# A change to a kernel

A Trainium2 kernel in raw Bass. Each change is traced through the code before it is run; then its result is given, and at the end why.

## The inputs

From the reference program:

~~~python
D_MODEL = 1024
BATCH = 1
SEQ = 256
DEPTH = 1
D_MIX = D_MODEL
D_ATT = D_MIX // 2
ATT_HEAD_DIM = 64
ATT_HEADS = D_ATT // ATT_HEAD_DIM
D_MLSTM = D_MIX - D_ATT
MLSTM_HEADS = 4
MLSTM_HEAD_DIM = D_MLSTM // MLSTM_HEADS
IN_WIDTH = 3 * D_ATT + 4 * D_MLSTM + 2 * MLSTM_HEADS
MOBA_BLOCK = 256
MOBA_TOPK = 3
MOBA_Q_CHUNK = 32
ROPE_THETA = 10000.0
MLSTM_CHUNK = 128
CONV_WIDTH = 4
N_GROUPS = 4
EXPERTS_PER_GROUP = 8
N_EXPERTS = N_GROUPS * EXPERTS_PER_GROUP
TOP_K_EXPERTS = 2
D_EXPERT = 512
MOE_BLOCK_ROWS = 256
NORM_EPS = 1e-6
NEG_INF = -1e30
DEPTH_2 = 2
N_MEM = 256
EPS = 1e-6
SEQ_WIDTH = 2 * D_MODEL
XA_HEADS = 4
XA_HEAD_DIM = D_MODEL // XA_HEADS
XA_WIDTH = XA_HEADS * XA_HEAD_DIM
MIX_WIDTH = SEQ_WIDTH + XA_WIDTH
GLA_HEADS = 4
GLA_DK = (D_MODEL // 2) // GLA_HEADS
GLA_DV = SEQ_WIDTH // GLA_HEADS
GLA_RANK = 16
GLA_TAU = 16.0
GLA_CHUNK = 64
S5_GROUP = 16
S5_GROUPS = SEQ_WIDTH // S5_GROUP
S5_STATE = 64
S5_CHUNK = 128
S5_DT_MIN = 1e-3
S5_DT_MAX = 1e-1
def setup_inputs(seed=0):
    out = dict(first_inputs(seed))
    for name, value in second_inputs(seed + 1).items():
        if name != "x":
            out[name + "_2"] = value
    return out
def setup_inputs(seed=0):
    import zlib
    import numpy as np
    out = dict(_drawn_inputs(seed))
    spreads = {}
    factors = {'norm1_g': 5.428,
     'conv_b': 8.0,
     'attn_out_g': 7.101,
     'mlstm_out_g': 8.0,
     'norm2_g': 3.912,
     'b_rg': 8.0,
     'b_re': 7.808,
     'norm_w_2': 3.109,
     'mem_norm_w_2': 8.0,
     'gla_gate_bias_2': 2.916,
     'gla_out_norm_w_2': 6.811,
     's5_lam_re_2': 200.0,
     's5_b_glu_2': 64.0,
     'final_norm_w_2': 22.489,
     's5_lam_im_2': 25.304,
     's5_log_step_2': 27.68,
     's5_b_re_2': 35.664,
     's5_b_im_2': 35.544,
     's5_c_re_2': 35.08,
     's5_c_im_2': 35.136}
    for name, (base, spread) in spreads.items():
        noise = np.random.default_rng([zlib.crc32(name.encode()), seed]).standard_normal(out[name].shape)
        drawn = base * np.exp(spread * noise) if base else spread * noise
        out[name] = jnp.asarray(drawn.astype(out[name].dtype))
    for name, factor in factors.items():
        out[name] = (out[name] * factor).astype(out[name].dtype)
    return out
~~~

## The kernel

This version passes the check below. Parts that the changes do not touch are left out, as marked.

~~~python
from contextlib import ExitStack
import numpy as np
import concourse.bass as bass
from concourse import mybir
F32 = mybir.dt.float32
F32R = mybir.dt.float32r
BF16 = mybir.dt.bfloat16
I32 = mybir.dt.int32
U32 = mybir.dt.uint32
ALU = mybir.AluOpType
ACT = mybir.ActivationFunctionType
AX = mybir.AxisListType.X
P = 128
# ... lines 14 to 20 left out
RING = 3
TILE = 4096
PI = 3.1415925
TWO_PI = 2.0 * np.pi
# ... lines 25 to 28 left out
FRONT = ("A0", "A2", "A1", "A3", "Q", "K", "V", "U0", "A4", "U1", "A5", "VM", "OM", "A6", "A7", "M0", "A8", "A9",
# ... lines 30 to 32 left out
T_END_FIRST = len(FRONT)
T_GLA = T_END_FIRST + 1
T_GLA_OUT = T_GLA + 14
T_S5 = T_GLA_OUT + 6
# ... lines 37 to 64 left out
class Core:
    def __init__(self, nc, ctx, dram):
        self.nc, self.ctx, self.dram = nc, ctx, dram
        self.ring = self.sb("ring", [P, RING, TILE])
# ... lines 69 to 71 left out
        self.hT = self.sb("hT", [P, KD, TOK])
# ... lines 73 to 79 left out
        self.landed = [self.sem(f"weights_landed_{j}") for j in range(RING)]
        self.tile_done = self.sem("tile_done")
        self.stage_sems = []
    def sb(self, name, shape, dt=F32, ctx=None):
        return (ctx or self.ctx).enter_context(self.nc.sbuf_tensor(name, shape, dt))
    def sem(self, name):
        if self.stage_sems is None:
            return self.ctx.enter_context(self.nc.semaphore(name))
        self.stage_sems.append(self.nc.alloc_semaphore(name))
        return self.stage_sems[-1]
# ... lines 90 to 113 left out
def bc(ap, axis, n):
    ap = ap.unsqueeze(axis)
    shape = list(ap.shape)
    shape[axis] = n
    return ap.broadcast_to(shape)
def stream(k, sp, used_from, used_to):
    n0, n1 = used_from + RING, min(used_to + RING, T_END)
    def load(n, j):
        sp.wait_ge(k.tile_done, n - (RING - 1))
        sp.dma_start(k.ring[:, j, :], k.dram["weights"][n]).then_inc(k.landed[j], 16)
    body = (n1 - n0) // RING
    if body > 1:
        with sp.Fori(0, body) as i:
            for j in range(RING):
                sp.wait_ge(k.tile_done, i * RING + (n0 + j - (RING - 1)))
                sp.dma_start(k.ring[:, (n0 + j) % RING, :],
                             k.dram["weights"][bass.ds(i * RING + (n0 + j), 1)].rearrange("a p n -> (a p) n")
                             ).then_inc(k.landed[(n0 + j) % RING], 16)
        n0 += body * RING
    for n in range(n0, n1):
        load(n, n % RING)
# ... lines 135 to 144 left out
def range_reduce(dve, r, n, ang):
    dve.tensor_scalar(n, ang, 1.0 / TWO_PI, ROUND, ALU.mult, ALU.add)
    dve.drain()
    dve.tensor_scalar(n, n, -ROUND, None, ALU.add)
    dve.drain()
    dve.scalar_tensor_tensor(out=r, in0=n, scalar=-TWO_PI_A, in1=ang, op0=ALU.mult, op1=ALU.add)
    dve.drain()
    dve.scalar_tensor_tensor(out=r, in0=n, scalar=-TWO_PI_B, in1=r, op0=ALU.mult, op1=ALU.add)
    dve.drain()
    dve.scalar_tensor_tensor(out=r, in0=n, scalar=-TWO_PI_C, in1=r, op0=ALU.mult, op1=ALU.add)
    dve.drain()
    return dve.tensor_scalar(r, r, PI, -PI, ALU.min, ALU.max)
def quarter_turn(dve, r, n, angle):
    dve.tensor_scalar(n, angle, PI / 2, -TWO_PI, ALU.is_gt, ALU.mult)
    dve.tensor_scalar(r, angle, float(np.pi / 2), None, ALU.add)
    dve.drain()
    dve.tensor_tensor(r, r, n, ALU.add)
    dve.drain()
    return dve.tensor_scalar(r, r, PI, -PI, ALU.min, ALU.max)
class TwoBanks:
# ... lines 165 to 182 left out
    def full(self, p):
        if self.tile(p) is not None:
            return self.k.tile_done, self.tile(p) + 1
# ... lines 186 to 218 left out
        last = pe.matmul(banks.bank(p)[:, f:f + 1], part[:, f * P:(f + 1) * P], k.c("quarters")[:, 0:1],
                         start=True, stop=True)
# ... lines 221 to 226 left out
def stage_mix(k, a):
    nc, d = k.nc, k.dram
    with ExitStack() as ctx:
        sb = lambda n, s, dt=F32: k.sb(n, s, dt, ctx=ctx)
# ... lines 231 to 245 left out
        ang, red, redc, turns = (r1[:, 1024 + 64 * i:1088 + 64 * i].rearrange("p (t n) -> p t n", t=TT) for i in range(4))
# ... lines 247 to 282 left out
        with nc.Block() as block:
            @block.sync
            def _(sp):
# ... lines 286 to 308 left out
            def _(pe):
# ... lines 310 to 460 left out
            def _(act):
# ... lines 462 to 550 left out
            def _(pool):
                pool.memset(q4[:], 0.0).then_inc(q4_zeroed, 1)
                pool.wait_ge(x_summed, TT)
                rsqrt_mean(k, pool, rstd_x[:], ss_x[:], D).then_inc(x_rstd_ready, 1)
                pool.wait_ge(mem_summed, TT)
                rsqrt_mean(k, pool, rstd_m[:], ss_m[:], D).then_inc(mem_rstd_ready, 1)
                for i, (heads, width) in enumerate(((slice(0, 8), 64), (slice(8, 12), 128))):
                    pool.wait_ge(squares, i + 1)
                    pool.tensor_scalar(hr[:, :, heads], hs[:, :, heads], 1.0 / width, EPS, ALU.mult, ALU.add)
                    pool.drain()
                    for t in range(TT):
                        last = pool.tensor_tensor(out=hr[:, t, heads], in0=hr[:, t, heads],
                                                  in1=k.c("minus_half")[:, heads], op=ALU.pow)
                    last.then_inc(rstd_ready, 1)
            @block.vector
            def _(dve):
# ... lines 567 to 809 left out
def load_expert(k, sp, a, e, j):
    for h in range(2):
        at = slice(h * TILE // 2, (h + 1) * TILE // 2)
        ring = a["ring2"] if e == 0 else k.ring
        sp.dma_start(ring[:, j, at], k.dram["experts"][3 * e + j][:, at]).then_inc(a["expert_landed"][e][j][h], 16)
def stage_route(k, a):
    with ExitStack() as ctx:
        sb = lambda name, s, dt=F32: k.sb(name, s, dt, ctx=ctx)
# ... lines 818 to 836 left out
        with k.nc.Block() as block:
            @block.sync
            def _(sp):
# ... lines 840 to 857 left out
            def _(pe):
# ... lines 859 to 900 left out
            def _(pool):
                pool.memset(a["y"][:], 0.0)
                pool.memset(a["selT"][:], 0.0)
                pool.drain()
                pool.sem_inc(zeroed, 1)
                pool.wait_ge(summed, TT)
                rsqrt_mean(k, pool, rstd[:], ss[:], D).then_inc(rstd_ready, 1)
            @block.scalar
            def _(act):
# ... lines 910 to 932 left out
            def _(dve):
# ... lines 934 to 1020 left out
def stage_experts(k, a):
    S2, HALF = 2 * SLOTS, TILE // 2
    with ExitStack() as ctx:
        sb = lambda name, s, dt=F32: k.sb(name, s, dt, ctx=ctx)
# ... lines 1025 to 1032 left out
        landed, rings = a["expert_landed"], (a["ring2"], k.ring)
# ... lines 1034 to 1042 left out
        with k.nc.Block() as block:
            @block.sync
            def _(sp):
                n_pass = passes(sp)
                def load(b, step, tile):
                    for j in range(3):
                        sp.wait_ge(done, step * 3 + (j + 1 + DONE0))
                        for h in range(2):
                            at = slice(h * HALF, (h + 1) * HALF)
                            sp.dma_start(rings[b][:, j, at], tile(j)[:, at]).then_inc(landed[b][j][h], 16)
# ... lines 1053 to 1065 left out
            def _(pe):
# ... lines 1067 to 1131 left out
            def _(act):
                n_pass = passes(act)
                with act.Fori(0, n_pass) as p:
                    with act.Fori(0, N_EXP // 2) as i:
                        for b in range(2):
                            s = p * N_EXP + i * 2 + b
                            act.wait_ge(done, s * 3 + (2 + DONE0))
                            act.activation(gate[:], h_ps[lower, :], ACT.Silu).then_inc(silu_done, 1)
                            act.wait_ge(selT_done, s + 2)
                            act.copy(selT[:, b, :], selT_ps).then_inc(selT_ready, 1)
                            act.wait_ge(act_turned, s + 1)
                            act.copy(act_t[:], actT_ps).then_inc(act_t_ready, 1)
                            act.wait_ge(done, s * 3 + (3 + DONE0))
                            act.copy(y[:], y_ps).then_inc(y_ready, 1)
            @block.vector
            def _(dve):
# ... lines 1148 to 1176 left out
def stage_first_end(k, a):
    with ExitStack() as ctx:
# ... lines 1179 to 1186 left out
        with k.nc.Block() as block:
            @block.vector
            def _(dve):
# ... lines 1190 to 1209 left out
            def _(act):
                for t in range(TT):
                    for i, (sem, src, junk) in enumerate(((x_ready, k.x, sq), (xg_ready, xg, sq_g))):
                        act.wait_ge(sem, t + 1)
                        act.activation(junk[:, t], src[:, t], ACT.Square, accum_out=ss[:, t, i:i + 1]).then_inc(summed, 1)
                for t in range(TT):
                    act.wait_ge(*((half_done, 1) if t == 0 else (k.tile_done, T_END_FIRST + 1)))
                    act.activation(a["vm"][:, t, 512:1024], k.ps[:, 6 + t, :], ACT.Copy).then_inc(vm_out, 1)
            @block.gpsimd
            def _(pool):
                for t in range(TT):
                    pool.wait_ge(summed, 2 * t + 1)
                    mean, tiny, both, turn_by, keep_by = (stat[:, t, i:i + 1] for i in range(5))
                    pool.tensor_scalar(mean, ss[:, t, 0:1], 1.0 / D, EPS, ALU.mult, ALU.add)
                    pool.drain()
                    pool.tensor_scalar(tiny, mean, EPS, None, ALU.mult)
                    pool.tensor_tensor(out=keep_by, in0=mean, in1=k.c("minus_half")[:, 0:1], op=ALU.pow)
                    pool.wait_ge(summed, 2 * t + 2)
                    pool.tensor_scalar(both, ss[:, t, 1:2], 1.0 / D, None, ALU.mult)
                    pool.drain()
                    pool.tensor_tensor(both, both, tiny, ALU.add)
                    pool.drain()
                    pool.tensor_tensor(out=turn_by, in0=both, in1=k.c("minus_half")[:, 0:1], op=ALU.pow
                                       ).then_inc(rstd_ready, 1)
            @block.tensor
            def _(pe):
                k.wait_tile(pe, T_END_FIRST)
                w = k.slot(T_END_FIRST)
                def memory_half(t, kks):
                    for kk in kks:
                        last = pe.matmul(k.ps[:, 6 + t, :], k.memT[:, kk, t * P:(t + 1) * P], w[:, kk, :],
                                         start=(kk == 0), stop=(kk == KD - 1), skip_group_check=True)
                    return last
                memory_half(0, range(KD)).then_inc(half_done, 1)
                memory_half(1, range(KD // 2))
                for t in range(TT):
                    pe.wait_ge(scaled, t + 1)
                    for f in range(KD):
                        last = pe.transpose(tps[:, t, f // 4, f % 4], xn[:, t, f * P:(f + 1) * P], k.c("ident"))
                        if f % 4 == 3:
                            last.then_inc(turned, 1)
                memory_half(1, range(KD // 2, KD)).then_inc(k.tile_done, 1)
# ... lines 1252 to 1274 left out
class Strassen:
# ... lines 1276 to 1283 left out
    def sum_weights(self, eng, i):
        n = self.first + i
        b11, b12, b21, b22 = self.weights_of(i)
        t1, t2, t4 = self.weight_sums[i % 2]
        eng.wait_ge(self.k.landed[n % RING], 16 * (n // RING + 1))
        if i >= self.fresh:
            eng.wait_ge(self.k.tile_done, n - 1)
# ... lines 1291 to 1295 left out
        eng.tensor_tensor(t4, b21, t2, ALU.subtract).then_inc(self.weights_ready, 1)
    def factors(self, i, rows, row_sums):
# ... lines 1298 to 1300 left out
        t1, t2, t4 = self.weight_sums[i % 2]
# ... lines 1302 to 1312 left out
class GateTiles(Strassen):
    def __init__(self, k, rows, row_sums, weight_sums, ctx):
        super().__init__(k, "glu", T_GLU, weight_sums, 2)
        self.rows, self.row_sums = rows, row_sums
        self.rows_ready, self.bank_done, self.bank_read, self.gate_summed = (
            k.sem(f"glu_{n}") for n in ("rows_ready", "bank_done", "bank_read", "summed"))
# ... lines 1319 to 1326 left out
    def pe_tile(self, pe, i):
# ... lines 1328 to 1332 left out
        for p in self.PRODUCTS:
# ... lines 1334 to 1340 left out
            if p == self.PRODUCTS[-1]:
                last.then_inc(k.tile_done, 1)
# ... lines 1343 to 1362 left out
    def dve_last_bank(self, dve, n):
        c11, c12, _c21, _c22 = self.quarters_of(n)
        dve.wait_ge(self.k.tile_done, self.first + 2 * n + 2)
# ... lines 1366 to 1368 left out
        dve.sem_inc(self.gate_summed, 1)
# ... lines 1370 to 1375 left out
class TokenTiles(Strassen):
    def __init__(self, k, name, first, src, row_sums, weight_sums, quarters, spare):
# ... lines 1378 to 1380 left out
        (self.rows_ready, self.part_done, self.p1_out, self.c11_out, self.u2_out, self.c22_out, self.rest_out) = (
            k.sem(f"{name}_{n}") for n in ("rows_ready", "part_done", "p1_out", "c11_out", "u2_out", "c22_out", "rest_out"))
# ... lines 1383 to 1406 left out
    def pe_second(self, pe, i):
# ... lines 1408 to 1410 left out
        self.pe_products(pe, i, 1, ("p4", "p3"), False).then_inc(self.k.tile_done, 1)
# ... lines 1412 to 1426 left out
    def dve_rest(self, dve, i):
        _c11, c12, c21, _c22 = self.quarters(i)
        dve.wait_ge(self.k.tile_done, self.first + i + 1)
# ... lines 1430 to 1432 left out
class OutProjection(Strassen):
    def __init__(self, k, name, first, zT, bases, row_sums, weight_sums, ctx, fresh=2, sq=None):
# ... lines 1435 to 1437 left out
        self.rows_ready = [k.sem(f"{name}_out_rows_ready_{kb}") for kb in range(3)]
        self.bank_done = k.sem(f"{name}_out_bank_done")
        self.added = k.sem(f"{name}_out_added")
        self.summed = k.sem(f"{name}_out_squared")
# ... lines 1442 to 1445 left out
        self.rstd_ready = k.sem(f"{name}_out_rstd_ready")
# ... lines 1447 to 1459 left out
    def pe_tile(self, pe, i, products=Strassen.PRODUCTS):
# ... lines 1461 to 1466 left out
        for p in products:
# ... lines 1468 to 1472 left out
            if p == self.PRODUCTS[-1]:
                last.then_inc(k.tile_done, 1)
            elif self.ends(i) and p in ("p6", "p7", "p4"):
                last.then_inc(self.bank_done, 1)
    def dve_add(self, dve, n):
        x11, x12, x21, x22 = (self.k.x[:, t, n * 512 + TOK * h:n * 512 + TOK * h + TOK] for t in range(TT) for h in range(2))
        v, add = self.part[:], lambda x, y: dve.tensor_tensor(x, x, y, ALU.add)
# ... lines 1480 to 1498 left out
        dve.wait_ge(self.k.tile_done, self.first + max(i for i in range(6) if self.order[i][0] == n) + 1)
        add(x12, self.sum_of(n, "p3"))
        add(x11, self.sum_of(n, "p2")).then_inc(self.added, 1)
    def act_squares(self, act, n):
        for j, t in enumerate((1, 0)):
            act.wait_ge(self.added, 2 * n + j + 1)
            act.activation(self.sq[:], self.k.x[:, t, n * 512:(n + 1) * 512], ACT.Square,
                           accum_out=self.ss[:, t, n:n + 1]).then_inc(self.summed, 1)
            act.drain()
# ... lines 1508 to 1514 left out
def stage_gla_layer(k, a):
    with ExitStack() as ctx:
        sb = lambda n, s: k.sb(n, s, ctx=ctx)
# ... lines 1518 to 1525 left out
        decay, ss, rstd, junk = sb("decay", [P, 16]), sb("o_ss", [P, 8]), sb("o_rstd", [P, 8]), sb("o_sq", [P, 512])
# ... lines 1527 to 1530 left out
        lr, li, ls, th, red, redc, t1, t2, ar, ai = (sb(f"s5_{x}", [P, 64]) for x in (
# ... lines 1532 to 1537 stand in the diff
        small = pieces(qT[:], P) + pieces(kT[:], P) + pieces(endT[:].rearrange("p h t s -> p (h t) s"), P)
        small += [k.row("gla_bias").rearrange("p (k n) -> p k n", k=4)] + pieces(xqT[:], P)
        large = pieces(state[:], TOK) + pieces(eq[:], TOK) + pieces(qk[:], TOK) + pieces(ek[:], TOK)
        out = OutProjection(k, "gla", T_GLA_OUT, zT, (0, 4), (small[0:3], small[3:6], small[6:9]), (large[0:3], large[3:6]),
# ... lines 1542 to 1545 left out
        tiles = TokenTiles(k, "gla_tm", T_GLA, k.hT, pieces(xqT[:], P),
# ... lines 1547 to 1554 left out
        (low_in, half_done, z_silu, out_dve, out_act, r_done, rT_ready, g_pre, abs_ready, log_ready, g_ready, cum_done, exp_done,
         dec_ready, turned, qkT_ready, att_done, att_ready, upd_done, state_ready, tile_out, o_ready, o_copied, summed,
         rstd_ready, gated, o_turned, z_ready, scored, max_ready, xa_exp_done, p_ready, p_turned, pT_ready,
         xa_out) = (k.sem(n) for n in names)
        lam_in, dt_ready, args_ready, trig_ready, ab_ready, ab_turned, ab_copied, ab_out, s5_scaled, s5_turned = (
            k.sem(x) for x in ("lam_in", "dt_ready", "s5_args_ready", "s5_trig_ready", "s5_ab_ready", "s5_ab_turned",
# ... lines 1561 to 1574 left out
        def wait_half(engine, i):
            if i % 2:
                engine.wait_ge(k.tile_done, T_GLA + i // 2 + 1)
# ... lines 1578 to 1581 left out
        endT_ps = k.ps[:, 4, :].rearrange("p (h t s) -> p h t s", h=4, t=TT)
        cross_ps = k.ps[0:64, 0, :].rearrange("p (i s) -> p i s", i=8)
# ... lines 1584 to 1596 stand in the diff
                    m, h = T_GLA + i // 2, i % 2
                    if h == 0:
# ... lines 1599 to 1604 left out
                    if i < 2:
                        for kk in range(KD):
                            last = pe.matmul(bank, k.hT[:, kk, h * P:(h + 1) * P], w[:, kk, :],
# ... lines 1608 to 1613 left out
                    last.then_inc(k.tile_done if h else half_done, 1)
# ... lines 1615 to 1726 left out
                last.then_inc(xa_out, 1)
# ... lines 1728 to 1732 left out
                pe.wait_ge(ab_ready, 1)
                pe.wait_ge(out.added, 2)
                pe.transpose(k.ps[:, 0, 0:P], ab[:].rearrange("p c n -> p (c n)"), k.c("ident")).then_inc(ab_turned, 1)
# ... lines 1736 to 1744 left out
            def _(act):
# ... lines 1746 to 1763 left out
                act.activation(decay[:], k.ps[:, 0, 0:16], ACT.Exp).then_inc(exp_done, 1)
# ... lines 1765 to 1776 left out
                for i in range(6, TM_END):
                    silu(i)
                    if i < 8:
# ... lines 1780 to 1785 stand in the diff
                for i in range(8):
# ... lines 1787 to 1799 stand in the diff
                act.dma_start(k.dram["s5_ab_rows"].rearrange("c n p -> (c n) p"), ab_T[:]).then_inc(ab_out, 16)
                out.act_squares(act, 1)
            @block.gpsimd
            def _(pool):
                for i in range(1, TM_END):
# ... lines 1805 to 1810 stand in the diff
                def take(i):
# ... lines 1812 to 1820 left out
                dve.tensor_tensor(g, two(0), bc(k.row("gla_bias"), 1, TT), ALU.add)
# ... lines 1822 to 1888 left out
                dve.wait_ge(rstd_ready, 1)
# ... lines 1890 to 1895 stand in the diff
                    dve.wait_ge(z_silu, m + 1)
                    last = dve.tensor_tensor(o, o, z_tm[m], ALU.mult)
# ... lines 1898 to 1903 stand in the diff
                    dve.drain()
# ... lines 1905 to 1912 left out
                dve.reciprocal(rs[:], rs[:])
# ... lines 1914 to 1920 left out
                dve.wait_ge(xa_out, 1)
                z = zT[:, 16:24, :]
                dve.tensor_tensor(z, z, fm(hi), ALU.mult).then_inc(z_ready, 1)
# ... lines 1924 to 1971 stand in the diff
                out.dve_add(dve, 1)
                for j, t in enumerate((1, 0)):
# ... lines 1974 to 1976 left out
                for j, t in enumerate((1, 0)):
                    for b in range(2):
                        dve.wait_ge(s5_turned, 2 * j + b + 1)
                        dve.tensor_tensor(k.hT[:, 4 * b:4 * b + 4, t * P:(t + 1) * P], hT_ps[:, t, b],
                                          bc(gain[:, 4 * b:4 * b + 4], 2, P), ALU.mult)
def stage_s5_scan(k, a):
    with ExitStack() as ctx:
        sb = lambda name, s: k.sb(name, s, ctx=ctx)
# ... lines 1985 to 1999 stand in the diff
        u_of = lambda q: a["uT"][:, q, :].rearrange("p (c e) -> p e c", e=2)
        vr, vi = (k.ps[:, 0:4, c * S:(c + 1) * S] for c in range(2))
# ... lines 2002 to 2009 left out
        with k.nc.Block() as block:
            @block.sync
            def _(sp):
                def load_b(q):
                    sp.dma_start(b_fm[:, q % 2], k.dram["s5_b"][q]).then_inc(b_in[q % 2], 16)
                    for j in range(4):
# ... lines 2016 to 2022 stand in the diff
                    sp.wait_ge(k.tile_done, T_S5 + m - (RING - 1))
                    sp.dma_start(k.ring[:, (T_S5 + m) % RING, :], k.dram["weights"][T_S5 + m]
                                 ).then_inc(k.landed[(T_S5 + m) % RING], 16)
# ... lines 2026 to 2028 left out
                sp.dma_start(own[:], k.dram["pair_diag"]).then_inc(own_in, 16)
# ... lines 2030 to 2032 left out
                load_tile(RING)
                for q in range(N):
# ... lines 2035 to 2063 stand in the diff
                    m, h = T_S5 + i // 2, i % 2
                    if h == 0:
# ... lines 2066 to 2073 left out
                    if i < 28:
                        rhs = k.hT if i < 24 else k.memT
# ... lines 2076 to 2079 left out
                    last.then_inc(k.tile_done if h else half_done, 1)
                def bu(q):
                    pe.wait_ge(b_in[q % 2], 80 * (q // 2 + 1))
                    pe.wait_ge(ab_ready, q + 1)
                    pe.wait_ge(half_out, q // 2 + 1)
                    if q:
                        pe.wait_ge(bu_used, q)
                    for c in range(2):
                        for e, w in enumerate((ab, b_fm[:, q % 2])):
                            for j in range(4):
                                rows = slice(32 * j, 32 * j + 32)
                                last = pe.matmul(k.ps[:, j, c * S:(c + 1) * S], w[rows, c, :], u_of(q)[rows, e, :],
# ... lines 2092 to 2104 stand in the diff
                    pe.wait_ge(skip_ready, q + 1)
# ... lines 2106 to 2115 stand in the diff
                half(1)
                bu(0)
# ... lines 2118 to 2129 stand in the diff
                    b = q % 2
                    if q >= 2:
                        act.wait_ge(table_used, q - 1)
                    for j in range(4):
                        act.activation(sin[b][:, j, :], even, ACT.Copy, scale=a["turns"][:, 4 * q + j:4 * q + j + 1],
                                       bias=ROUND)
                    act.drain()
                    act.activation(sin[b][:], sin[b][:], ACT.Copy, bias=-ROUND).then_inc(n_ready, 1)
                def tables(q):
                    b = q % 2
                    act.wait_ge(frac_ready, q + 1)
                    act.activation(cos[b][:], sin[b][:], ACT.Abs)
                    act.drain()
                    act.activation(sin[b][:], sin[b][:], ACT.Sin, scale=6.2831845)
                    act.activation(cos[b][:], cos[b][:], ACT.Sin, scale=-6.2831845,
                                   bias=a["half_pi"][:]).then_inc(turn_ready, 1)
                def take(i):
                    act.wait_ge(k.tile_done if i % 2 else half_done, T_S5 + i // 2 + 1 if i % 2 else i // 2 + 1)
# ... lines 2148 to 2164 left out
            def _(dve):
                def fraction(q):
                    b = q % 2
                    dve.wait_ge(n_ready, q + 1)
                    for j in range(4):
                        last = dve.scalar_tensor_tensor(out=sin[b][:, j, :], in0=even,
                                                        scalar=a["turns"][:, 4 * q + j:4 * q + j + 1], in1=sin[b][:, j, :],
                                                        op0=ALU.mult, op1=ALU.subtract)
                    last.then_inc(frac_ready, 1)
                def step_in(q):
                    dve.wait_ge(b_in[q % 2], 80 * (q // 2 + 1))
                    b = b_fm[:, q % 2]
                    for c in range(2):
                        dve.tensor_tensor(t_ab[:, c], b, bc(a_fm[:, q % 2, c, :], 1, 2), ALU.mult)
                    dve.drain()
                    dve.tensor_tensor(ab[:, 0, :], t_ab[:, 0, 0, :], t_ab[:, 1, 1, :], ALU.subtract)
                    dve.tensor_tensor(ab[:, 1, :], t_ab[:, 0, 1, :], t_ab[:, 1, 0, :], ALU.add).then_inc(ab_ready, 1)
                def take_y(q):
                    dve.wait_ge(y_done, q + 1)
                    u, out = (x.rearrange("p e c -> p c e") for x in (
# ... lines 2185 to 2198 stand in the diff
                    dve.tensor_tensor(z_im[:], vi, cos[b][:], ALU.mult)
                    dve.tensor_tensor(t_re[:], vi, sin[b][:], ALU.mult)
                    dve.tensor_tensor(t_im[:], vr, sin[b][:], ALU.mult).then_inc(bu_used, 1)
                    if q < N - 1:
# ... lines 2203 to 2206 left out
                    dve.tensor_tensor(z_im[:], z_im[:], t_im[:], ALU.subtract)
                    dve.drain()
                    for j in range(4):
                        d = a["decay"][:, 4 * q + j:4 * q + j + 1].broadcast_to([P, S])
# ... lines 2211 to 2218 stand in the diff
                    dve.tensor_tensor(t_im[:], z_re[:], sin[b][:], ALU.mult)
                    dve.drain()
                    dve.sem_inc(table_used, 1)
# ... lines 2222 to 2227 stand in the diff
def stage_s5_out(k, a, out_dram):
    with ExitStack() as ctx:
        sb = lambda name, s: k.sb(name, s, ctx=ctx)
        sig, p, pT = sb("glu_sig", [P, 2, 4, TOK]), sb("xa1_p", [P, 8, TOK]), sb("xa1_pT", [P, 4, 2, TOK])
        mx, rs = sb("xa1_mx", [P, 8]), sb("xa1_rs", [P, 8])
        rows, rows_in = k.hold_rows(("final_norm",), ctx), k.sem("final_row_in")
        names = ("xa1_scored", "xa1_max_ready", "xa1_exp_done", "xa1_p_ready", "xa1_turned", "xa1_pT_ready", "xa1_out_done",
                 "y_gelu", "z_silu", "sig_ready", "z_ready", "xa1_z_ready", "sig_used", "stored", "normed", "gate_turned")
        (scored, max_ready, exp_done, p_ready, turned, pT_ready, out_done, y_gelu, z_silu, sig_ready, z_ready,
         xa_z_ready, sig_used, stored, normed, gate_turned) = (k.sem(n) for n in names)
# ... lines 2238 to 2251 left out
        with k.nc.Block() as block:
            @block.sync
            def _(sp):
                sp.dma_start(*rows).then_inc(rows_in, 16)
                stream(k, sp, T_GLU, T_END)
                for j, t in enumerate((1, 0)):
                    sp.wait_ge(normed, j + 1)
                    sp.dma_start(out_dram.rearrange("a (t p) d -> p (a t) d", p=P)[:, t, :], k.x[:, t, :]
                                 ).then_inc(stored, 16)
                sp.wait_ge(stored, 16 * TT)
            @block.tensor
            def _(pe):
# ... lines 2264 to 2307 left out
            def _(act):
# ... lines 2309 to 2328 left out
            def _(dve):
# ... lines 2330 to 2357 left out
                def gate(n):
# ... lines 2359 to 2362 left out
                    dve.sem_inc(sig_used, 1)
# ... lines 2364 to 2394 left out
            def _(pool):
                out.pool_rstd(pool)
# ... lines 2397 to 2401 left out
        a["coef"] = k.sb("s5_coef", [P, 4, 16, 2, 4], ctx=ctx)
# ... lines 2403 to 2443 left out
def s5_arrays(g):
# ... lines 2445 to 2448 left out
    b_by_state = np.zeros((16, 2, 64, 2, 4, 2, 16), np.float32)
# ... lines 2450 to 2464 left out
def kernel(**inputs):
# ... lines 2466 to 2491 left out
    weights = np.concatenate(groups, axis=0)
# ... lines 2493 to 2513 left out
    arrays = {
        "weights": weights, "experts": experts, "cols": cols, "rows": rows, **constants(),
# ... lines 2516 to 2523 left out
    fed, dram = {}, {}
# ... lines 2525 to 2530 stand in the diff
    return run_bass_kernel_spmd(nc, [fed], core_ids=[0]).results[0]["out_0"]
~~~

## The check

Each version is built for the chip and then run in the instruction-level simulator with its race detector on. The run must end, and the outputs must be finite and agree with the reference within bounds. A version can fail by a data race, a semaphore race, a deadlock, NaN or inf, wrong values, a read of memory that it has not written, or a refusal by the build. The simulator fills memory that was never written with NaN and refuses most reads of bytes that still belong to an earlier tile. The race detector takes semaphore waits and drains, with what follows from them, as order. Queue order serves between TensorE's matmuls and transposes, except in the row-tile case below; on another engine it does not order a compute instruction's write after an earlier compute instruction's read, whatever the distance. It also counts as data races, when nothing orders them, two engines on one PSUM bank and 32-partition quadrant, reads included; two matmuls from different row tiles of one tiling mode into one bank and quadrant; and two Pool instructions in which different Q7 cores both read or both write the same 16 partitions, the cores being counted from each operand's start partition. A wait on an engine's compute instruction covers its earlier compute instructions. Most reads of SBUF or PSUM bytes last written under another tensor's name are refused, padding included.

## Change 1, to the kernel above

~~~diff
--- before.py
+++ after.py
@@ -1532,6 +1532,11 @@
             "lam_re", "lam_im", "log_step", "th", "red", "redc", "t1", "t2", "ar", "ai"))
         ab, ab_T = sb("s5_ab", [P, 2, 64]), sb("s5_ab_rows_sb", [P, P])
         xn, zT = v[:, :, 0:1024], a["zT"]
+        c_bar, c_tmp = sb("c_bar_out", [P, 3, 2, 2, 4, 32]), sb("c_tmp", [P, 2, 2, 4, 32])
+        c_raw = [x.rearrange("p (q j c g) -> p q j c g", q=y, j=4, c=2) for x, y in (
+            (k.hT[:].rearrange("p f t -> p (f t)"), 8), (v[:, 0, 1024:2048], 4), (v[:, 1, 1024:2048], 4))]
+        raw_of = lambda q: c_raw[0][:, q] if q < 8 else c_raw[q // 4 - 1][:, q % 4]
+        c_in, c_ready, c_out, coef_ready = (k.sem(f"s5_c_{x}") for x in ("in", "ready", "out", "coef_ready"))
         flat = lambda x: x.rearrange("p a n -> p (a n)")
         pieces = lambda x, n: [flat(x)[:, i * 4 * n:(i + 1) * 4 * n].rearrange("p (k n) -> p k n", k=4)
                                for i in range(flat(x).shape[1] // (4 * n))]
@@ -1584,13 +1589,25 @@
         with k.nc.Block() as block:
             @block.sync
             def _(sp):
+                def load(n):
+                    sp.wait_ge(k.tile_done, n - (RING - 1))
+                    sp.dma_start(k.ring[:, n % RING, :], k.dram["weights"][n]).then_inc(k.landed[n % RING], 16)
                 sp.dma_start(w_rank[:], k.dram["w_rank"]).then_inc(low_in, 16)
                 sp.dma_start(w_up[:], k.dram["w_up"]).then_inc(low_in, 16)
                 sp.dma_start(*rows).then_inc(low_in, 16)
                 for dst, name in ((lr, "lam_re_s"), (li, "lam_im_s"), (ls, "log_step_s")):
                     sp.dma_start(dst[:], k.dram[name]).then_inc(lam_in, 16)
-                stream(k, sp, T_END_FIRST, T_S5)
+                stream(k, sp, T_END_FIRST, T_GLA_OUT)
+                for h, q in ((0, 0), (1, 8), (2, 12)):
+                    n = 8 if h == 0 else 4
+                    if h == 1:
+                        load(T_GLA_OUT + RING)
+                        sp.wait_ge(xa_out, 1)
+                    sp.dma_start(c_raw[h], k.dram["s5_c"][q:q + n].rearrange("q p j c g -> p q j c g")).then_inc(c_in, 16)
+                for n in range(T_GLA_OUT + RING + 1, T_S5 + RING):
+                    load(n)
                 sp.wait_ge(ab_out, 16)
+                sp.wait_ge(c_out, 16 * 16)
             @block.tensor
             def _(pe):
                 def half(i):
@@ -1780,6 +1797,12 @@
                         tiles.act_c11(act, i + 2)
                     if i == 6:
                         tiles.act_p1(act, 9)
+                act.wait_ge(lam_in, 48)
+                act.activation(ls[:], ls[:], ACT.Exp).then_inc(dt_ready, 1)
+                act.wait_ge(args_ready, 1)
+                act.activation(a["decay"][:], a["decay"][:], ACT.Exp)
+                act.activation(ai[:], red[:], ACT.Sin)
+                act.activation(ar[:], redc[:], ACT.Sin).then_inc(trig_ready, 1)
                 for i in range(FM, HALVES):
                     take(i)
                 act.wait_ge(max_ready, 1)
@@ -1787,13 +1810,11 @@
                     last = act.activation(p[:, i, :], s_ps[:, i, :], ACT.Exp, bias=mx[:, i:i + 1], scale=1.0 / 16.0,
                                           accum_out=rs[:, i:i + 1])
                 last.then_inc(xa_exp_done, 1)
-                act.wait_ge(lam_in, 48)
-                act.activation(ls[:], ls[:], ACT.Exp).then_inc(dt_ready, 1)
-                act.wait_ge(args_ready, 1)
-                act.activation(a["decay"][:], a["decay"][:], ACT.Exp)
-                act.activation(ai[:], red[:], ACT.Sin)
-                act.activation(ar[:], redc[:], ACT.Sin).then_inc(trig_ready, 1)
-                out.act_squares(act, 0)
+                for q in range(16):
+                    if q == 10:
+                        out.act_squares(act, 0)
+                    act.wait_ge(c_ready, q + 1)
+                    act.dma_start(k.dram["s5_c_bar"][q], c_bar[:, q % 3].rearrange("p c e j g -> p (c e j g)")).then_inc(c_out, 16)
                 act.wait_ge(ab_turned, 1)
                 act.activation(ab_T[:], k.ps[:, 0, 0:P], ACT.Copy).then_inc(ab_copied, 1)
                 act.wait_ge(ab_copied, 1)
@@ -1805,6 +1826,21 @@
                     tiles.sum_weights(pool, i)
                 pool.wait_ge(summed, 8)
                 rsqrt_mean(k, pool, rstd[:], ss[:], 512).then_inc(rstd_ready, 1)
+                pool.wait_ge(coef_ready, 1)
+                for q in range(16):
+                    pool.wait_ge(c_in, 16 if q < 8 else 48)
+                    b = q % 3
+                    if q >= 3:
+                        pool.wait_ge(c_out, 16 * (q - 2))
+                    c_re, c_im = (bc(raw_of(q)[:, :, c, :], 1, 2) for c in range(2))
+                    cr, neg_cr, neg_ci = (bc(a["coef"][:, i, q], 3, 32) for i in (0, 2, 3))
+                    pool.tensor_tensor(c_bar[:, b, 0], c_re, cr, ALU.mult)
+                    pool.tensor_tensor(c_bar[:, b, 1], c_re, neg_ci, ALU.mult)
+                    pool.tensor_tensor(c_tmp[:, 0], c_im, neg_ci, ALU.mult)
+                    pool.tensor_tensor(c_tmp[:, 1], c_im, neg_cr, ALU.mult)
+                    pool.drain()
+                    pool.tensor_tensor(c_bar[:, b], c_bar[:, b], c_tmp[:], ALU.add).then_inc(c_ready, 1)
+                    pool.drain()
                 out.pool_rstd(pool)
             @block.vector
             def _(dve):
@@ -1890,6 +1926,14 @@
                 normalise(0)
                 tiles.dve_rest(dve, 9)
                 normalise(1)
+                dve.wait_ge(dt_ready, 1)
+                dve.tensor_tensor(a["decay"][:], lr[:], ls[:], ALU.mult)
+                dve.tensor_tensor(th[:], li[:], ls[:], ALU.mult)
+                dve.drain()
+                range_reduce(dve, red[:], t1[:], th[:])
+                dve.drain()
+                dve.tensor_scalar(a["turns"][:], red[:], 1.0 / TWO_PI, None, ALU.mult)
+                quarter_turn(dve, redc[:], t1[:], red[:]).then_inc(args_ready, 1)
                 dve.drain()
                 for m in range(4):
                     o = v[:, :, m * 512:(m + 1) * 512]
@@ -1898,6 +1942,40 @@
                     if m % 2:
                         last.then_inc(gated, 1)
                 dve.drain()
+                dve.wait_ge(trig_ready, 1)
+                dve.tensor_tensor(ab[:, 0, :], ar[:], a["decay"][:], ALU.mult)
+                dve.tensor_tensor(ab[:, 1, :], ai[:], a["decay"][:], ALU.mult)
+                dve.tensor_tensor(t1[:], lr[:], lr[:], ALU.mult)
+                dve.tensor_tensor(t2[:], li[:], li[:], ALU.mult)
+                dve.drain()
+                dve.sem_inc(ab_ready, 1)
+                dve.tensor_tensor(a["decay"][:], a["decay"][:], a["decay"][:], ALU.mult)
+                dve.tensor_scalar(ar[:], ab[:, 0, :], -1.0, None, ALU.add)
+                dve.tensor_tensor(t1[:], t1[:], t2[:], ALU.add)
+                dve.drain()
+                dve.reciprocal(t1[:], t1[:])
+                dve.tensor_tensor(th[:], ar[:], lr[:], ALU.mult)
+                dve.tensor_tensor(red[:], ab[:, 1, :], li[:], ALU.mult)
+                dve.tensor_tensor(redc[:], ab[:, 1, :], lr[:], ALU.mult)
+                dve.tensor_tensor(t2[:], ar[:], li[:], ALU.mult)
+                dve.drain()
+                dve.tensor_tensor(th[:], th[:], red[:], ALU.add)
+                dve.tensor_tensor(redc[:], redc[:], t2[:], ALU.subtract)
+                dve.drain()
+                pairs = lambda x: x.rearrange("p (q j) -> p q j", j=4)
+                coef_re, coef_im = a["coef"][:, 0], a["coef"][:, 1]
+                dve.tensor_tensor(coef_re[:, :, 0, :], pairs(th[:]), pairs(t1[:]), ALU.mult)
+                dve.tensor_tensor(coef_im[:, :, 0, :], pairs(redc[:]), pairs(t1[:]), ALU.mult)
+                dve.drain()
+                dve.tensor_tensor(pairs(th[:]), coef_re[:, :, 0, :], pairs(ab[:, 0, :]), ALU.mult)
+                dve.tensor_tensor(pairs(t2[:]), coef_im[:, :, 0, :], pairs(ab[:, 1, :]), ALU.mult)
+                dve.tensor_tensor(pairs(red[:]), coef_re[:, :, 0, :], pairs(ab[:, 1, :]), ALU.mult)
+                dve.tensor_tensor(pairs(redc[:]), coef_im[:, :, 0, :], pairs(ab[:, 0, :]), ALU.mult)
+                dve.drain()
+                dve.tensor_tensor(coef_re[:, :, 1, :], pairs(th[:]), pairs(t2[:]), ALU.subtract)
+                dve.tensor_tensor(coef_im[:, :, 1, :], pairs(red[:]), pairs(redc[:]), ALU.add)
+                dve.drain()
+                dve.tensor_scalar(a["coef"][:, 2:4], a["coef"][:, 0:2], -1.0, None, ALU.mult).then_inc(coef_ready, 1)
                 for r in range(2):
                     dve.wait_ge(o_turned, KD * (r + 1))
                     dve.tensor_copy(zT[:, 8 * r:8 * r + 8, :], fm(lo)).then_inc(z_ready, 1)
@@ -1924,48 +2002,6 @@
                 dve.drain()
                 out.dve_rows(dve, 2)
                 out.sum_weights(dve, 3)
-                dve.wait_ge(dt_ready, 1)
-                dve.tensor_tensor(a["decay"][:], lr[:], ls[:], ALU.mult)
-                dve.tensor_tensor(th[:], li[:], ls[:], ALU.mult)
-                dve.drain()
-                range_reduce(dve, red[:], t1[:], th[:])
-                dve.drain()
-                dve.tensor_scalar(a["turns"][:], red[:], 1.0 / TWO_PI, None, ALU.mult)
-                quarter_turn(dve, redc[:], t1[:], red[:]).then_inc(args_ready, 1)
-                dve.wait_ge(trig_ready, 1)
-                dve.tensor_tensor(ab[:, 0, :], ar[:], a["decay"][:], ALU.mult)
-                dve.tensor_tensor(ab[:, 1, :], ai[:], a["decay"][:], ALU.mult)
-                dve.tensor_tensor(t1[:], lr[:], lr[:], ALU.mult)
-                dve.tensor_tensor(t2[:], li[:], li[:], ALU.mult)
-                dve.drain()
-                dve.sem_inc(ab_ready, 1)
-                dve.tensor_tensor(a["decay"][:], a["decay"][:], a["decay"][:], ALU.mult)
-                dve.tensor_scalar(ar[:], ab[:, 0, :], -1.0, None, ALU.add)
-                dve.tensor_tensor(t1[:], t1[:], t2[:], ALU.add)
-                dve.drain()
-                dve.reciprocal(t1[:], t1[:])
-                dve.tensor_tensor(th[:], ar[:], lr[:], ALU.mult)
-                dve.tensor_tensor(red[:], ab[:, 1, :], li[:], ALU.mult)
-                dve.tensor_tensor(redc[:], ab[:, 1, :], lr[:], ALU.mult)
-                dve.tensor_tensor(t2[:], ar[:], li[:], ALU.mult)
-                dve.drain()
-                dve.tensor_tensor(th[:], th[:], red[:], ALU.add)
-                dve.tensor_tensor(redc[:], redc[:], t2[:], ALU.subtract)
-                dve.drain()
-                pairs = lambda x: x.rearrange("p (q j) -> p q j", j=4)
-                coef_re, coef_im = a["coef"][:, 0], a["coef"][:, 1]
-                dve.tensor_tensor(coef_re[:, :, 0, :], pairs(th[:]), pairs(t1[:]), ALU.mult)
-                dve.tensor_tensor(coef_im[:, :, 0, :], pairs(redc[:]), pairs(t1[:]), ALU.mult)
-                dve.drain()
-                dve.tensor_tensor(pairs(th[:]), coef_re[:, :, 0, :], pairs(ab[:, 0, :]), ALU.mult)
-                dve.tensor_tensor(pairs(t2[:]), coef_im[:, :, 0, :], pairs(ab[:, 1, :]), ALU.mult)
-                dve.tensor_tensor(pairs(red[:]), coef_re[:, :, 0, :], pairs(ab[:, 1, :]), ALU.mult)
-                dve.tensor_tensor(pairs(redc[:]), coef_im[:, :, 0, :], pairs(ab[:, 0, :]), ALU.mult)
-                dve.drain()
-                dve.tensor_tensor(coef_re[:, :, 1, :], pairs(th[:]), pairs(t2[:]), ALU.subtract)
-                dve.tensor_tensor(coef_im[:, :, 1, :], pairs(red[:]), pairs(redc[:]), ALU.add)
-                dve.drain()
-                dve.tensor_scalar(a["coef"][:, 2:4], a["coef"][:, 0:2], -1.0, None, ALU.mult)
                 out.dve_add(dve, 0)
                 out.sum_weights(dve, 4)
                 out.sum_weights(dve, 5)
@@ -1985,15 +2021,16 @@
         S = TOK // 2
         b_fm, b_sm, a_fm = sb("b_raw", [P, 2, 2, P]), sb("b_by_state", [P, 2, 2, P]), sb("s5_a_rows", [P, 2, 2, P])
         ab, t_ab = sb("ab_bar", [P, 2, P]), sb("ab_tmp", [P, 2, 2, P])
-        craw, cb, ct = sb("c_raw", [P, 2, 4, 2, 32]), sb("c_bar", [P, 2, 2, 2, 4, 32]), sb("c_tmp", [P, 2, 2, 4, 32])
+        cb = sb("c_bar", [P, 3, 2, 2, 4, 32])
         skip, own = sb("skip", [P, P]), sb("pair_diag", [P, P])
         sin, cos = ([sb(f"s5_{x}{i}", [P, 4, S]) for i in range(2)] for x in ("sin", "cos"))
         z_re, z_im, t_re, t_im = (sb(f"s5_{x}", [P, 4, S]) for x in ("z_re", "z_im", "t_re", "t_im"))
-        x_re, x_im = (sb(f"s5_{x}", [P, 4, S + 1]) for x in ("x_re", "x_im"))
-        b_in, c_in, bs_in = ([k.sem(f"s5_{x}_in_{i}") for i in range(2)] for x in ("b", "c", "b_by_state"))
-        names = ("own_in", "c_bar_ready", "ab_bar_ready", "bu_done", "bu_used", "n_ready", "frac_ready", "turn_ready",
+        x_re, x_im = (sb(f"s5_{x}", [P, 2, 4, S + 1]) for x in ("x_re", "x_im"))
+        b_in, bs_in = ([k.sem(f"s5_{x}_in_{i}") for i in range(2)] for x in ("b", "b_by_state"))
+        cb_in = [k.sem(f"s5_c_bar_in_{i}") for i in range(3)]
+        names = ("own_in", "ab_bar_ready", "bu_done", "bu_used", "n_ready", "frac_ready", "turn_ready",
                  "table_used", "rotated", "skip_done", "skip_ready", "y_done", "y_out", "first_half_done", "half_out")
-        (own_in, cb_ready, ab_ready, bu_done, bu_used, n_ready, frac_ready, turn_ready, table_used, rotated, skip_done,
+        (own_in, ab_ready, bu_done, bu_used, n_ready, frac_ready, turn_ready, table_used, rotated, skip_done,
          skip_ready, y_done, y_out, half_done, half_out) = (k.sem(f"s5_{x}") for x in names)
         N = 16
         even = k.c("iota256").rearrange("p (c e) -> p e c", e=2)[:, 0, :]
@@ -2016,7 +2053,7 @@
                         sp.dma_start(a_fm[32 * j:32 * j + 32, q % 2], k.dram["s5_ab_rows"][:, 4 * q + j, :]
                                      .partition_broadcast(32)).then_inc(b_in[q % 2], 16)
                 def load_c(q):
-                    sp.dma_start(craw[:, q % 2], k.dram["s5_c"][q]).then_inc(c_in[q % 2], 16)
+                    sp.dma_start(cb[:, q % 3].rearrange("p c e j g -> p (c e j g)"), k.dram["s5_c_bar"][q]).then_inc(cb_in[q % 3], 16)
                 def load_bs(q):
                     sp.dma_start(b_sm[:, q % 2], k.dram["s5_b_by_state"][q]).then_inc(bs_in[q % 2], 16)
                 def load_tile(m):
@@ -2035,29 +2072,14 @@
                     if q + 2 < N:
                         sp.wait_ge(bu_done, q + 1)
                         load_b(q + 2)
-                        sp.wait_ge(cb_ready, q + 1)
+                        if q:
+                            sp.wait_ge(y_done, q)
                         load_c(q + 2)
                         sp.wait_ge(skip_done, q + 1)
                         load_bs(q + 2)
                     for i in halves_of[q]:
                         if i % 2:
                             load_tile(i // 2 + RING)
-            @block.gpsimd
-            def _(pool):
-                for q in range(N):
-                    b = q % 2
-                    pool.wait_ge(c_in[b], 16 * (q // 2 + 1))
-                    if q >= 2:
-                        pool.wait_ge(y_done, q - 1)
-                    c_re, c_im = (bc(craw[:, b, :, c, :], 1, 2) for c in range(2))
-                    cr, neg_cr, neg_ci = (bc(a["coef"][:, i, q], 3, 32) for i in (0, 2, 3))
-                    pool.tensor_tensor(cb[:, b, 0], c_re, cr, ALU.mult)
-                    pool.tensor_tensor(cb[:, b, 1], c_re, neg_ci, ALU.mult)
-                    pool.tensor_tensor(ct[:, 0], c_im, neg_ci, ALU.mult)
-                    pool.tensor_tensor(ct[:, 1], c_im, neg_cr, ALU.mult)
-                    pool.drain()
-                    pool.tensor_tensor(cb[:, b], cb[:, b], ct[:], ALU.add).then_inc(cb_ready, 1)
-                    pool.drain()
             @block.tensor
             def _(pe):
                 def half(i):
@@ -2092,13 +2114,13 @@
                                                  start=(e == 0), stop=(e == 1), skip_group_check=True)
                     last.then_inc(bu_done, 1)
                 def skip_product(q):
-                    pe.wait_ge(cb_ready, q + 1)
+                    pe.wait_ge(cb_in[q % 3], 16 * (q // 3 + 1))
                     pe.wait_ge(bs_in[q % 2], 16 * (q // 2 + 1))
                     if q >= 2:
                         pe.wait_ge(y_out, q - 1)
                     for c in range(2):
                         last = pe.matmul(k.ps[:, 4 + q % 2, 2 * S:3 * S], b_sm[:, q % 2, c, :],
-                                         cb[:, q % 2, c, 0].rearrange("p j g -> p (j g)"), start=(c == 0), stop=(c == 1),
+                                         cb[:, q % 3, c, 0].rearrange("p j g -> p (j g)"), start=(c == 0), stop=(c == 1),
                                          skip_group_check=True)
                     last.then_inc(skip_done, 1)
                 def y(q):
@@ -2106,10 +2128,10 @@
                     pe.wait_ge(rotated, q + 1)
                     out = k.ps[:, 4 + q % 2, :]
                     pe.matmul(out[:, 0:S], skip[:], u_of(q)[:, 0, :], start=True, stop=False, skip_group_check=True)
-                    for c, x in enumerate((x_re, x_im)):
+                    for c, x in enumerate((x_re[:, q % 2], x_im[:, q % 2])):
                         for e in range(2):
                             for j in range(4):
-                                last = pe.matmul(out[32 * j:32 * j + 32, e * S:(e + 1) * S], cb[:, q % 2, c, 1 - e, j, :],
+                                last = pe.matmul(out[32 * j:32 * j + 32, e * S:(e + 1) * S], cb[:, q % 3, c, 1 - e, j, :],
                                                  x[:, j, e:e + S], start=False, stop=(c == 1), skip_group_check=True)
                     last.then_inc(y_done, 1)
                 half(0)
@@ -2118,12 +2140,14 @@
                 for q in range(N):
                     now = halves_of[q]
                     half(now[0])
+                    if q:
+                        y(q - 1)
                     if q < N - 1:
                         bu(q + 1)
                     skip_product(q)
                     for i in now[1:]:
                         half(i)
-                    y(q)
+                y(N - 1)
             @block.scalar
             def _(act):
                 def numbers(q):
@@ -2185,14 +2209,14 @@
                         u_of(q), k.ps[:, 4 + q % 2, 0:TOK].rearrange("p (e c) -> p e c", e=2)))
                     dve.scalar_tensor_tensor(out=u, in0=u, in1=out, scalar=k.col("s5_d", q),
                                              op0=ALU.mult, op1=ALU.add).then_inc(y_out, 1)
-                dve.memset(x_re[:, :, 0:1], 0.0)
-                dve.memset(x_im[:, :, 0:1], 0.0)
+                dve.memset(x_re[:, :, :, 0:1], 0.0)
+                dve.memset(x_im[:, :, :, 0:1], 0.0)
                 fraction(0)
                 step_in(0)
                 dve.wait_ge(own_in, 16)
                 for q in range(N):
                     b = q % 2
-                    e_re, e_im = x_re[:, :, 1:], x_im[:, :, 1:]
+                    e_re, e_im = x_re[:, b, :, 1:], x_im[:, b, :, 1:]
                     dve.wait_ge(turn_ready, q + 1)
                     dve.wait_ge(bu_done, q + 1)
                     dve.tensor_tensor(z_re[:], vr, cos[b][:], ALU.mult)
@@ -2211,8 +2235,6 @@
                         dve.tensor_tensor_scan(z_re[:, j, :], d, z_re[:, j, :], 0.0, ALU.mult, ALU.add)
                         dve.tensor_tensor_scan(z_im[:, j, :], d, z_im[:, j, :], 0.0, ALU.mult, ALU.add)
                     dve.drain()
-                    if q:
-                        take_y(q - 1)
                     dve.tensor_tensor(e_re, z_re[:], cos[b][:], ALU.mult)
                     dve.tensor_tensor(e_im, z_im[:], cos[b][:], ALU.mult)
                     dve.tensor_tensor(t_re[:], z_im[:], sin[b][:], ALU.mult)
@@ -2222,6 +2244,8 @@
                     dve.tensor_tensor(e_re, e_re, t_re[:], ALU.subtract)
                     dve.tensor_tensor(e_im, e_im, t_im[:], ALU.add).then_inc(rotated, 1)
                     dve.wait_ge(skip_done, q + 1)
+                    if q:
+                        take_y(q - 1)
                     dve.tensor_tensor(skip[:], k.ps[:, 4 + b, 2 * S:3 * S], own[:], ALU.mult).then_inc(skip_ready, 1)
                     dve.drain()
                 take_y(N - 1)
@@ -2525,6 +2549,7 @@
     for name, value in arrays.items():
         fed[f"in_{name}"] = np.ascontiguousarray(value)
         dram[name] = nc.dram_tensor(f"in_{name}", value.shape, mybir.dt.from_np(value.dtype), kind="ExternalInput").ap()
+    dram["s5_c_bar"] = nc.dram_tensor("s5_c_bar", (16, P, 512), F32).ap()
     dram["s5_ab_rows"] = nc.dram_tensor("s5_ab_rows", (2, 64, P), F32).ap()
     out = nc.dram_tensor("out_0", (1, TOK, D), F32, kind="ExternalOutput").ap()
     build(nc, dram, out)
~~~

### Trace

1. Hunks in order.
 - `stage_gla_layer` allocations add `c_bar_out` [P,3,2,2,4,32], `c_tmp`, raw views over `k.hT` and `v[:, t, 1024:2048]`, and sems `c_in`, `c_ready`, `c_out`, `coef_ready`.
 - SP splits the stream at `T_GLA_OUT`, adds three raw loads on `c_in`, and adds a final wait `c_out` 256.
 - ACT moves the exp and trig work ahead of the FM takes and adds 16 stores to `s5_c_bar`.
 - Pool adds the coefficient products for q = 0..15.
 - DVE moves the step arithmetic to before the gates and after them.
 - `stage_s5_scan`: `cb` gets three slots, `x_re`/`x_im` get two, the Pool block goes, `cb_in[3]` comes, `y(q-1)` moves into iteration q, and `take_y` moves after `skip_done`.
 - A DRAM tensor `s5_c_bar` (16,P,512) is declared.

2. Shapes. `k.hT` has KD*TOK = 8*256 = 2048 floats a partition. With q=8, j=4, c=2, g=32 that is 8*256 = 2048. Each `v` half-row is 1024 = 4*256. `raw_of(q)[:, :, c, :]` is [P,4,32], broadcast to [P,2,4,32]. `a["coef"][:, i, q]` is [P,2,4], broadcast to the same shape. A `c_bar` slot is 2*2*4*32 = 512 floats, which matches the DRAM row. All Pool operands lie in SBUF, so Pool may use them.

3. Space. The GLA stage grows by 6144 + 2048 = 8192 bytes a partition. The scan stage loses `craw` (2048) and `ct` (2048), and gains 2048 in `cb` and 2*4*129*4 = 4128 in `x_re`/`x_im`, net +2080. The totals cannot be formed, because the other allocations are left out.

4. Is `k.hT` still being read when load h=0 overwrites it? The stream's last tile is n = T_GLA_OUT+2, whose wait is `tile_done >= T_GLA_OUT`. That value needs all 14 GLA tiles, and the last of them comes after every PE read of `hT` in those tiles. Closed for PE.

5. The later DVE write into `k.hT` follows `s5_turned`. That depends on the output scaling, which needs `out.pool_rstd`, placed after all 16 Pool products on Pool's queue. A wait on that instruction covers the products.

6. `v[:, t, 1024:2048]` is loaded after `sp.wait_ge(xa_out, 1)`. The transposes of the gated `o` are on PE, in lines left out. DVE waits for `o_turned` before its own `xa_out` wait, which is consistent with the transposes coming first on PE. Whether `out.sq` lies in these bytes is not printed.

7. DVE move. `dt_ready` comes from ACT after `lam_in` 48. ACT then waits `args_ready`, which DVE gives after `normalise(1)`, and only then takes FM halves. DVE's gates need `z_silu`, produced by ACT before the moved block. No cycle appears. DVE reads `ar`, `ai` and `decay` after `trig_ready`, and rewrites `red` and `redc` only after ACT has read them. Drains stand between dependent groups. `coef_ready` rides on the last coefficient write, and a drain precedes it.

8. SP move. `load(T_GLA_OUT + 3)` needs `tile_done` T_GLA_OUT+1, then SP waits `xa_out`. Out tiles 0..3 have been issued by then. The PE order around `xa_out` is left out, so how many tiles it needs cannot be counted.

9. `c_out`, run by hand. ACT: `act.wait_ge(c_ready, q + 1)`, then `act.dma_start(...).then_inc(c_out, 16)`, with no wait for an earlier store.
 - q=0: the Pool sum makes `c_ready` 1 and ACT issues store 0 from slot 0.
 - q=1 and q=2: `c_ready` reaches 2 and 3, and stores 1 and 2 are issued. Nothing has required store 0 to finish.
 - q=3: Pool waits `c_out >= 16` and then writes slot 0.
 Can stores 1 and 2 fill that 16? All three are in flight on one semaphore. The Trainium skill's DMA page says a semaphore shared by two in-flight DMAs can satisfy the earlier one's count with the later one's engine completions, and that completion is not FIFO per issuing engine. Eight increments of store 0 plus eight of store 1 give 16 while half of store 0 still reads slot 0.

10. Does some other line close this? The trips q=0..2 have no `c_out` wait at all. At q=4 the wait is 32 and stores 1..3 may be open; at q=9 it is 112 and stores 6..8 may be open; at q=15 it is 208 and stores 12..14 may be open. Every partial wait has the same form. The final SP wait of 256 equals all 16 stores and is exact, but it comes after the partial waits. Three buffers share one counter here, unlike `cb_in[q % 3]` in the scan. The suspicion stands: the wait can be met by different increments, and the overwrite behind it is unordered too.

11. `c_in` has the same pattern. Load h=0 adds 16, then SP waits only for `tile_done` and `xa_out` before h=1 and h=2 add 16 each. Pool's `wait_ge(c_in, 16)` stands behind `coef_ready`. Neither `xa_out` nor the tile count says that the raw load landed. Increments of h=1 can help meet 16. The wait of 48 is the full total and is exact.

12. Scan stage, `cb`. `load_c(q+2)` fills slot (q+2)%3, last used by q-1, after `y_done >= q`. The waits `16 * (q // 3 + 1)` are per slot: q=2 gives 16 and q=5 gives 32. Load 5 is issued at SP q=3 after `y_done` 3, by which time PE has consumed slot 2. Closed.

13. Scan stage, PE and DVE. DVE q=1 gives `rotated` 2, sees `skip_done` 2, runs `take_y(0)` after `y_done` 1, and then writes `skip`, which `y(0)` has finished reading. `x_re[:, 0]` is rewritten at q=2, after `take_y(0)` saw y(0) done. PE `skip_product(2)` waits `y_out` 1, so bank 4 is free. At q=15, `y(14)` precedes `skip_product(15)`, and `y(15)` follows the loop with `take_y(15)` behind it. SP's `y_done >= q` is met inside PE iteration q, before its skip product, so no cycle forms.

14. Removed Pool block. Its waits on `c_in[b]` and `y_done` go with it. The cross-stage replacement is the DRAM tensor, fully stored before SP leaves the GLA block by `c_out` 256.

15. Weighing. The numeric flow, the slots of the scan stage and the new operands hold up. The `c_out` waits of 16*(q-2), with up to three stores in flight on one semaphore, are ambiguous by construction, and `c_in` 16 is a second such wait. A detector that checks which increments can meet a wait is expected to report this first. The data race on `c_bar` slots is its consequence. The forecast is a semaphore race. The remaining doubt is whether the checker treats stores from one queue as ordered.

Verdict before the run: it fails with a semaphore race (chance of passing: 17 in 100).

### Result

The version failed with a semaphore race.

~~~text
SemaphoreRace: Pool (I-3489) waits for semaphore $106 s5_c_out >= 16, which can be met by Activation (I-3339) (incremented it to 16) and also by Activation (I-3343) (incremented it to 48): on hardware the wait may pass after either.
~~~

## Trying a fix

Step 9 names the fault: Pool's wait at q=3 for `s5_c_out >= 16` is met by store 0 (to 16) and also by store 2 (to 48), all unordered. Each slot needs its own count. Step 11's `c_in` wait for 16 is the same slip.

~~~diff
--- before.py
+++ after.py
@@ -1537,5 +1537,7 @@
             (k.hT[:].rearrange("p f t -> p (f t)"), 8), (v[:, 0, 1024:2048], 4), (v[:, 1, 1024:2048], 4))]
         raw_of = lambda q: c_raw[0][:, q] if q < 8 else c_raw[q // 4 - 1][:, q % 4]
-        c_in, c_ready, c_out, coef_ready = (k.sem(f"s5_c_{x}") for x in ("in", "ready", "out", "coef_ready"))
+        c_ready, coef_ready = (k.sem(f"s5_c_{x}") for x in ("ready", "coef_ready"))
+        c_in = [k.sem(f"s5_c_in_h{i}") for i in range(2)]
+        c_out = [k.sem(f"s5_c_out_{i}") for i in range(3)]
         flat = lambda x: x.rearrange("p a n -> p (a n)")
         pieces = lambda x, n: [flat(x)[:, i * 4 * n:(i + 1) * 4 * n].rearrange("p (k n) -> p k n", k=4)
@@ -1604,9 +1606,11 @@
                         load(T_GLA_OUT + RING)
                         sp.wait_ge(xa_out, 1)
-                    sp.dma_start(c_raw[h], k.dram["s5_c"][q:q + n].rearrange("q p j c g -> p q j c g")).then_inc(c_in, 16)
+                    sp.dma_start(c_raw[h], k.dram["s5_c"][q:q + n].rearrange("q p j c g -> p q j c g")
+                                 ).then_inc(c_in[min(h, 1)], 16)
                 for n in range(T_GLA_OUT + RING + 1, T_S5 + RING):
                     load(n)
                 sp.wait_ge(ab_out, 16)
-                sp.wait_ge(c_out, 16 * 16)
+                for i, stores in enumerate((6, 5, 5)):
+                    sp.wait_ge(c_out[i], 16 * stores)
             @block.tensor
             def _(pe):
@@ -1815,5 +1819,6 @@
                         out.act_squares(act, 0)
                     act.wait_ge(c_ready, q + 1)
-                    act.dma_start(k.dram["s5_c_bar"][q], c_bar[:, q % 3].rearrange("p c e j g -> p (c e j g)")).then_inc(c_out, 16)
+                    act.dma_start(k.dram["s5_c_bar"][q], c_bar[:, q % 3].rearrange("p c e j g -> p (c e j g)")
+                                  ).then_inc(c_out[q % 3], 16)
                 act.wait_ge(ab_turned, 1)
                 act.activation(ab_T[:], k.ps[:, 0, 0:P], ACT.Copy).then_inc(ab_copied, 1)
@@ -1829,8 +1834,8 @@
                 pool.wait_ge(coef_ready, 1)
                 for q in range(16):
-                    pool.wait_ge(c_in, 16 if q < 8 else 48)
+                    pool.wait_ge(c_in[q // 8], 16 * (q // 8 + 1))
                     b = q % 3
                     if q >= 3:
-                        pool.wait_ge(c_out, 16 * (q - 2))
+                        pool.wait_ge(c_out[b], 16 * (q // 3))
                     c_re, c_im = (bc(raw_of(q)[:, :, c, :], 1, 2) for c in range(2))
                     cr, neg_cr, neg_ci = (bc(a["coef"][:, i, q], 3, 32) for i in (0, 2, 3))
~~~

Before product q, slot q % 3 has had q // 3 stores, and its next store follows the wait through `c_ready`, so no other increment can meet the count. The final totals are 96, 80 and 80. `c_in[0]` gets only 16 and `c_in[1]` is awaited at its full 32. Three more semaphores are taken. The main doubt is a second fault that the first hid, in left-out uses of `v` or in the reordered scan stage. Chance of passing: 77 in 100.

The patched version passed the check.

The run confirms that separate counts clear the message and that the check finds no further fault in the patched version; the patched version was not run on a chip. The patch cures the fault and gives up nothing of the change: three slots and the same overlap remain. No run tested the `c_in` hunk alone, so its need is not proven. That the counts 16 and 48 belong to stores 0 and 2 is inferred from their size. The doubt about left-out lines did not come true.

## Why change 1 failed

The deciding rule is in the Trainium skill's DMA page: each participating engine posts its own +1, completion is not FIFO per issuing engine, and when two DMAs in flight share one semaphore, a wait for the first one's count can pass on the second one's engine completions. Before the change no store emptied these buffers: PE read `cb`, and Pool waited for `y_done` before a rewrite, while `c_in[b]` counted each raw slot by itself. By that page a chip can be harmed: Pool may overwrite a slot that its store still reads, putting wrong coefficients in `s5_c_bar`.

The trace in hindsight. The forecast was right, and step 9 decided it. Step 10's 32, 112, 208 and 256 recount correctly. The doubt in step 15, whether stores from one queue count as ordered, is settled for this wait: the checker does not take the increments of these stores on one semaphore as ordered. Step 11's second suspicion, `c_in >= 16` while load h=1 may be in flight, was not reported; the patched version has it no longer, since the load of h=0 has a semaphore to itself. Steps 6 and 8 say that they lack left-out lines; step 5's link from the scaling to `out.pool_rstd` and step 7's claim that `z_silu` comes before the moved block also rest on such lines.

To carry over. When several DMAs, loads or stores, count on one semaphore, ask at each wait whether a DMA that it does not count can be in flight beside one that it counts; if so, the wait does not show that the counted DMA has finished. A wait that counts every DMA issued so far is exact if any later DMA on that semaphore is issued only behind that wait.
